# A change to a kernel

A Trainium2 kernel in Tile for eight cores. Each change is traced through the code before it is run; then its result is given, and at the end why.

## The inputs

From the reference program:

~~~python
D_MODEL = 1024
BATCH = 1
SEQ = 1024
DEPTH = 1
CHUNK = 64
POOL_GROUPS = 4
POOL_WINDOWS = (2, 4, 8, 16)
POOL_WIDTH = D_MODEL // 2
POOL_GROUP_DIM = POOL_WIDTH // POOL_GROUPS
SB_HEAD_DIM = 64
SB_HEADS = D_MODEL // 128
SB_WIDTH = SB_HEADS * SB_HEAD_DIM
SB_BLOCK = 128
MEM_LEN = 256
X_HEADS = 4
X_HEAD_DIM = D_MODEL // 16
X_WIDTH = X_HEADS * X_HEAD_DIM
N_BRANCHES = 3
D_FF = -(-8 * D_MODEL // (3 * 256)) * 256
RMS_EPS = 1e-6
IN_WIDTH = POOL_WIDTH + 3 * SB_WIDTH + X_WIDTH + N_BRANCHES * D_MODEL
kernel_name = "hybrid_pool_stickbreak_memx_block"
_drawn_inputs = setup_float32
def setup_float32(seed: int = 0) -> dict:
    key = jax.random.key(0)
    ks = jax.random.split(key, 20)
    f32 = jnp.float32
    def nrm(k, shape, fan_in):
        return jax.random.normal(k, shape, f32) * (fan_in ** -0.5)
    def gain(k, shape):
        return 1.0 + 0.02 * jax.random.normal(k, shape, f32)
    L = DEPTH
    return {
        "x": jax.random.normal(ks[0], (BATCH, SEQ, D_MODEL), f32),
        "mem": jax.random.normal(ks[1], (BATCH, MEM_LEN, D_MODEL), f32),
        "norm_mix_pre": gain(ks[2], (L, D_MODEL)),
        "w_in": nrm(ks[3], (L, D_MODEL, IN_WIDTH), D_MODEL),
        "w_pool_mix": nrm(ks[4], (L, POOL_GROUPS, POOL_GROUP_DIM, POOL_GROUP_DIM), POOL_GROUP_DIM),
        "pool_scale": gain(ks[5], (L, POOL_WIDTH)),
        "w_pool_o": nrm(ks[6], (L, POOL_WIDTH, D_MODEL), POOL_WIDTH),
        "w_sb_o": nrm(ks[7], (L, SB_WIDTH, D_MODEL), SB_WIDTH),
        "norm_mem": gain(ks[8], (L, D_MODEL)),
        "w_mem_kv": nrm(ks[9], (L, D_MODEL, 2 * X_WIDTH), D_MODEL),
        "w_x_o": nrm(ks[10], (L, X_WIDTH, D_MODEL), X_WIDTH),
        "w_out": nrm(ks[11], (L, D_MODEL, D_MODEL), D_MODEL),
        "norm_mix_post": gain(ks[12], (L, D_MODEL)),
        "norm_ffn_pre": gain(ks[13], (L, D_MODEL)),
        "w_ffn_in": nrm(ks[14], (L, D_MODEL, 2 * D_FF), D_MODEL),
        "w_ffn_out": nrm(ks[15], (L, D_FF, D_MODEL), D_FF),
        "norm_ffn_post": gain(ks[16], (L, D_MODEL)),
    }
def setup_float32(seed=0):
    import zlib
    import numpy as np
    out = dict(_drawn_inputs(seed))
    spreads = {}
    factors = {'norm_mix_pre': 2.971,
     'pool_scale': 11.564,
     'norm_mem': 8.0,
     'norm_mix_post': 3.515,
     'norm_ffn_pre': 3.311,
     'norm_ffn_post': 17.547}
    for name, (base, spread) in spreads.items():
        noise = np.random.default_rng([zlib.crc32(name.encode()), seed]).standard_normal(out[name].shape)
        drawn = base * np.exp(spread * noise) if base else spread * noise
        out[name] = __import__('jax').numpy.asarray(drawn.astype(out[name].dtype))
    for name, factor in factors.items():
        out[name] = (out[name] * factor).astype(out[name].dtype)
    return out
def setup_inputs():
    return {k: jnp.asarray(v).astype(jnp.bfloat16) for k, v in setup_float32(0).items()}
~~~

## The kernel

This version passes the check below.

~~~python
from contextlib import ExitStack
from concourse import mybir, bass
BF = mybir.dt.bfloat16
F32 = mybir.dt.float32
FR = mybir.dt.float32r
A = mybir.ActivationFunctionType
OP = mybir.AluOpType
AX = mybir.AxisListType
G8 = [list(range(8))]
EPS = 1e-6
DFF = 2816
FO = 352
FT = ((0, 128), (128, 128), (256, 96))
def input_shard_spec():
    return {}
def kernel(tc, ins, outs):
    nc = tc.nc
    pid = nc.partition_id()
    x_d, mem_d = ins["x"][0], ins["mem"][0]
    w_in, w_mkv = ins["w_in"][0], ins["w_mem_kv"][0]
    w_fi, w_fo = ins["w_ffn_in"][0], ins["w_ffn_out"][0]
    with ExitStack() as es:
        P = es.enter_context(tc.sbuf_pool(name="p", bufs=1))
        W = es.enter_context(tc.sbuf_pool(name="w", bufs=2))
        PS = es.enter_context(tc.psum_pool(name="ps", bufs=2))
        def bank(name, tag, bufs, shape=(128, 512), dt=F32):
            return PS.tile(list(shape), dt, name=name, tag=tag, bufs=bufs)
        def mm_bank(shape=(128, 512), dt=F32):
            return bank("mm", "mm", 2, shape, dt)
        def z_bank(shape=(128, 512), dt=F32):
            return bank("z", "z", 4, shape, dt)
        def acc_bank(shape=(128, 512), dt=F32):
            return bank("acc", "acc", 2, shape, dt)
        def kview(ap):
            return ap.rearrange("(k p) n -> p k n", p=128)
        ld = nc.sync.dma_start
        x_all = P.tile([128, 8, 1024], BF, name="x_all", tag="xa")
        early = P.tile([128, 8192], BF, name="early", tag="e16")
        def eview(i, n, pat, **kw):
            return early[:, i:i + n].rearrange(pat, **kw)
        wqk = eview(0, 1024, "p (k n) -> p k n", k=8)
        wvp = eview(1024, 1024, "p (k n) -> p k n", k=8)
        nT = eview(2048, 1024, "p (k w f) -> p k w f", k=8, w=2)
        xp = eview(3072, 1024, "p (h m) -> p h m", h=4)
        xpT = eview(4096, 1024, "p (h m) -> p h m", h=8)
        wmT = eview(5120, 512, "p (g m) -> p g m", g=4)
        wps = eview(5632, 512, "p (g m) -> p g m", g=4)
        wpo = eview(6144, 512, "p (g m) -> p g m", g=4)
        wmix = eview(6656, 512, "p (g m) -> p g m", g=4)
        gcol = P.tile([128, 8], BF, name="gcol")
        def ldx(t):
            ld(out=x_all[:, t, :], in_=x_d[t * 128:(t + 1) * 128, :])
        ldx(0)
        ldx(1)
        nc.scalar.dma_start(out=gcol[:], in_=ins["norm_mix_pre"][0].rearrange("(k p) -> p k", p=128))
        ldx(2)
        ldx(3)
        for j in range(2):
            ld(out=wqk[:, :, j * 64:(j + 1) * 64], in_=kview(w_in[:, bass.ds(512 + j * 512 + pid * 64, 64)]))
        ldx(4)
        ldx(5)
        ld(out=wvp[:, :, 0:64], in_=kview(w_in[:, bass.ds(1536 + pid * 64, 64)]))
        ld(out=wvp[:, :, 64:128], in_=kview(w_in[:, bass.ds(pid * 64, 64)]))
        ldx(6)
        ldx(7)
        memb = P.tile([128, 2, 2, 1024], BF, name="memb", tag="t2")
        mem_t, mn = memb[:, 0], memb[:, 1]
        ld(out=mem_t, in_=mem_d.rearrange("(t p) d -> p t d", p=128))
        gmem = P.tile([128, 8], BF, name="gmem")
        ld(out=gmem[:], in_=ins["norm_mem"][0].rearrange("(k p) -> p k", p=128))
        wt1 = P.tile([128, 8, 768], BF, name="wt1", tag="t1")
        wmkv, wxq = wt1[:, :, 0:512], wt1[:, :, 512:768]
        ld(out=wmkv, in_=kview(w_mkv))
        wg = P.tile([128, 8, 3, 128], BF, name="wg")
        for b in range(3):
            ld(out=wg[:, :, b, :], in_=kview(w_in[:, bass.ds(2304 + b * 1024 + pid * 128, 128)]))
        ld(out=wxq, in_=kview(w_in[:, 2048:2304]))
        ld(out=wmix[:], in_=ins["w_pool_mix"][0].rearrange("g c d -> c g d"))
        pscol = P.tile([128, 4], BF, name="pscol")
        ld(out=pscol[:], in_=ins["pool_scale"][0].rearrange("(k p) -> p k", p=128))
        ld(out=wpo[:], in_=kview(ins["w_pool_o"][0][:, bass.ds(pid * 128, 128)]))
        wxo = P.tile([128, 2, 128], BF, name="wxo")
        ld(out=wxo[:], in_=kview(ins["w_x_o"][0][:, bass.ds(pid * 128, 128)]))
        wsb = P.tile([128, 4, 128], BF, name="wsb")
        for r in range(8):
            ld(out=wsb[r * 16:(r + 1) * 16, :, :], in_=ins["w_sb_o"][0][r * 64:(r + 1) * 64, bass.ds(pid * 128, 128)].rearrange("(c p) n -> p c n", p=16))
        g2col = P.tile([128, 8], BF, name="g2col")
        ld(out=g2col[:], in_=ins["norm_ffn_pre"][0].rearrange("(k p) -> p k", p=128))
        gpost = P.tile([128, 512], BF, name="gpost")
        gfin = P.tile([128, 512], BF, name="gfin")
        xres = [P.tile([128, 512], BF, name=f"xres{w}") for w in range(2)]
        for h in range(2):
            hp, hc = slice(h * 64, h * 64 + 64), slice(h * 512, h * 512 + 512)
            ld(out=gpost[hp, :], in_=ins["norm_mix_post"][0][hc].unsqueeze(0).broadcast_to([64, 512]))
            ld(out=gfin[hp, :], in_=ins["norm_ffn_post"][0][hc].unsqueeze(0).broadcast_to([64, 512]))
            for w in range(2):
                ld(out=xres[w][hp, :], in_=x_d[bass.ds(w * 512 + pid * 64, 64), hc])
        dummy = P.tile([128, 1], F32, name="dummy")
        nc.gpsimd.memset(dummy[:], 0.5)
        dout = P.tile([128, 1], F32, name="dout")
        nc.scalar.activation(dout[:], dummy[:], A.Softplus)
        idf = P.tile([128, 128], F32, name="idf")
        nc.gpsimd.memset(idf[:], 1.0)
        nc.gpsimd.affine_select(out=idf[:], in_=idf[:], pattern=[[1, 128]], compare_op=OP.is_equal, fill=0.0, base=0, channel_multiplier=-1)
        idb = P.tile([128, 128], BF, name="idb")
        nc.vector.tensor_copy(idb[:], idf[:])
        onesf = P.tile([128, 128], F32, name="onesf")
        nc.gpsimd.memset(onesf[:], 1.0)
        onesr = P.tile([128, 128], FR, name="onesr")
        nc.vector.tensor_copy(onesr[:], onesf[:])
        nonesr = P.tile([128, 128], FR, name="nonesr")
        nc.vector.tensor_scalar_mul(nonesr[:], onesf[:], -1.0)
        trif = P.tile([128, 128], F32, name="trif")
        nc.gpsimd.memset(trif[:], -1.0)
        nc.gpsimd.affine_select(out=trif[:], in_=trif[:], pattern=[[-1, 128]], compare_op=OP.is_ge, fill=0.0, base=0, channel_multiplier=1)
        ntri = P.tile([128, 128], FR, name="ntri")
        nc.vector.tensor_copy(ntri[:], trif[:])
        maskneg = P.tile([128, 128], BF, name="maskneg")
        nc.gpsimd.memset(maskneg[:], 0.0)
        nc.gpsimd.affine_select(out=maskneg[:], in_=maskneg[:], pattern=[[1, 128]], compare_op=OP.is_gt, fill=-1e30, base=0, channel_multiplier=-1)
        pair = P.tile([128, 128], F32, name="pair")
        nc.vector.tensor_scalar_mul(pair[:], idf[:], 1.0 / 1024)
        nc.vector.tensor_scalar_mul(pair[:, 0:64], idf[:, 0:64], 1.0 / 1024)
        pairx = P.tile([128, 128], F32, name="pairx")
        nc.gpsimd.memset(pairx[:], 0.0)
        for b0 in (64, -64):
            nc.gpsimd.affine_select(out=pairx[:], in_=pairx[:], pattern=[[1, 128]], compare_op=OP.not_equal, fill=1.0 / 1024, base=b0, channel_multiplier=-1)
        nc.vector.tensor_tensor(pair[:], pair[:], pairx[:], OP.add)
        nhalf = P.tile([128, 8], F32, name="nhalf")
        nc.gpsimd.memset(nhalf[:], -0.5)
        wtab = P.tile([128, 8], F32, name="wtab")
        for r in range(8):
            nc.gpsimd.memset(wtab[:, r:r + 1], float(2 << (r // 2)))
        wcol = P.tile([128, 2], F32, name="wcol")
        nc.vector.tensor_copy(wcol[:, 0:1], wtab[:, bass.ds(pid, 1)])
        nc.vector.reciprocal(wcol[:, 1:2], wcol[:, 0:1])
        dif = P.tile([128, 128], F32, name="dif")
        nc.gpsimd.iota(dif[:], pattern=[[1, 128]], base=0, channel_multiplier=-1, allow_small_or_imprecise_dtypes=True)
        tp1 = P.tile([128, 128], F32, name="tp1")
        nc.gpsimd.iota(tp1[:], pattern=[[1, 128]], base=1, channel_multiplier=0, allow_small_or_imprecise_dtypes=True)
        pm = P.tile([128, 128], F32, name="pm")
        nc.vector.tensor_scalar(pm[:], dif[:], wcol[:, 0:1], None, OP.is_lt)
        nc.vector.scalar_tensor_tensor(pm[:], dif[:], 0.0, pm[:], OP.is_ge, OP.mult)
        pmain = P.tile([128, 128], FR, name="pmain")
        nc.vector.scalar_tensor_tensor(pmain[:], pm[:], wcol[:, 1:2], idf[:], OP.mult, OP.subtract)
        nc.vector.tensor_scalar(tp1[:], tp1[:], wcol[:, 0:1], None, OP.min)
        nc.vector.reciprocal(tp1[:], tp1[:])
        nc.vector.tensor_tensor(tp1[:], pm[:], tp1[:], OP.mult)
        pfirst = P.tile([128, 128], FR, name="pfirst")
        nc.vector.tensor_tensor(pfirst[:], tp1[:], idf[:], OP.subtract)
        nc.vector.tensor_scalar(pm[:, 0:16], dif[:, 0:16], 128.0, wcol[:, 0:1], OP.add, OP.is_lt)
        pprev = P.tile([128, 16], FR, name="pprev")
        nc.vector.tensor_scalar(pprev[:], pm[:, 0:16], wcol[:, 1:2], None, OP.mult)
        xT = P.tile([128, 8, 1024], BF, name="xT", tag="xT")
        rbc = P.tile([128, 1024], F32, name="rbc")
        r_col = P.tile([128, 8], F32, name="r_col")
        ss = P.tile([128, 8], F32, name="ss")
        def stat(t, eng):
            junk = W.tile([128, 1024], BF, name="junk" + eng, bufs=1)
            if eng == "a":
                nc.scalar.activation(junk[:], x_all[:, t, :], A.Square, accum_out=ss[:, t:t + 1])
            else:
                nc.vector.scalar_tensor_tensor(junk[:], x_all[:, t, :], 1.0, x_all[:, t, :], OP.mult, OP.mult, accum_out=ss[:, t:t + 1])
        tps = {}
        def trans(w, t):
            if t == 0:
                tps[w] = [z_bank((128, 2, 512), BF) for _ in range(4)]
            for k in range(8):
                nc.tensor.transpose(tps[w][k // 2][:, k % 2, t * 128:(t + 1) * 128], x_all[:, w * 4 + t, k * 128:(k + 1) * 128], idb[:])
        def evac(w):
            for k in range(8):
                o = xT[:, k, w * 512:(w + 1) * 512]
                i = tps[w][k // 2][:, k % 2, :]
                if k % 8 in (1, 4, 6):
                    nc.scalar.activation(o, i, A.Copy, scale=gcolf[:, k:k + 1])
                else:
                    nc.vector.tensor_scalar_mul(o, i, gcolf[:, k:k + 1])
        def rstd_w(w):
            s4 = slice(w * 4, w * 4 + 4)
            nc.gpsimd.tensor_scalar(r_col[:, s4], ss[:, s4], 1.0 / 1024, EPS, OP.mult, OP.add)
            nc.gpsimd.tensor_tensor(r_col[:, s4], r_col[:, s4], nhalf[:, 0:4], OP.pow)
            rps = acc_bank()
            for t in range(4):
                dg = W.tile([128, 128], FR, name="dg")
                nc.vector.tensor_scalar_mul(dg[:], idf[:], r_col[:, w * 4 + t:w * 4 + t + 1])
                nc.tensor.matmul(rps[:, t * 128:(t + 1) * 128], lhsT=onesr[:], rhs=dg[:], start=True, stop=True)
            nc.vector.tensor_copy(rbc[:, w * 512:(w + 1) * 512], rps[:])
        qT = P.tile([64, 1024], FR, name="qT", tag="k0")
        kT = P.tile([64, 1024], FR, name="kT", tag="k1")
        V = P.tile([128, 8, 64], BF, name="V")
        pin = P.tile([128, 8, 64], FR, name="pin")
        ws = [slice(0, 512), slice(512, 1024)]
        def qk_mm(w):
            qk = mm_bank()
            for k in range(8):
                nc.tensor.matmul(qk[:], lhsT=wqk[:, k, :], rhs=xT[:, k, ws[w]], start=(k == 0), stop=(k == 7))
            return qk
        def qk_ev(w, qk):
            nc.vector.scalar_tensor_tensor(qT[:, ws[w]], qk[0:64, :], 0.125, rbc[0:64, ws[w]], OP.mult, OP.mult)
            nc.vector.tensor_tensor(kT[:, ws[w]], qk[64:128, :], rbc[64:128, ws[w]], OP.mult)
        def vp(w):
            vps = mm_bank((128, 4, 128))
            for t in range(4):
                for k in range(8):
                    nc.tensor.matmul(vps[:, t, :], lhsT=xT[:, k, w * 512 + t * 128:w * 512 + (t + 1) * 128], rhs=wvp[:, k, :], start=(k == 0), stop=(k == 7))
            rb = r_col[:, w * 4:w * 4 + 4].unsqueeze(2).broadcast_to([128, 4, 64])
            nc.vector.tensor_tensor(V[:, w * 4:w * 4 + 4, :], vps[:, :, 0:64], rb, OP.mult)
            nc.vector.tensor_tensor(pin[:, w * 4:w * 4 + 4, :], vps[:, :, 64:128], rb, OP.mult)
        gcolf = P.tile([128, 8], F32, name="gcolf")
        nc.vector.tensor_copy(gcolf[:], gcol[:])
        stat(0, "a")
        stat(1, "v")
        for t in range(4):
            trans(0, t)
        evac(0)
        stat(2, "a")
        stat(3, "v")
        trans(1, 0)
        trans(1, 1)
        qkA = qk_mm(0)
        rstd_w(0)
        qk_ev(0, qkA)
        stat(4, "a")
        trans(1, 2)
        trans(1, 3)
        vp(0)
        evac(1)
        stat(5, "v")
        stat(6, "a")
        stat(7, "v")
        wo = P.tile([128, 8, 1024], BF, name="wo", tag="xa")
        for kk in range(2):
            ld(out=wo[:, 4 * kk:4 * kk + 4, :], in_=kview(ins["w_out"][0][kk * 512:(kk + 1) * 512, :]))
        def z_into(ps, j, i):
            off = max(0, i * 128 - j * 512)
            nc.tensor.matmul(ps[:, off:512], lhsT=kT[:, i * 128:(i + 1) * 128], rhs=qT[:, j * 512 + off:(j + 1) * 512], start=True, stop=True)
            if i >= 4 * j:
                nc.tensor.matmul(ps[:, off:off + 128], lhsT=idb[:], rhs=maskneg[:], start=False, stop=True, skip_group_check=True)
            return off
        sp = {}
        sp_all = P.tile([128, 4608], FR, name="sp_all", tag="sp")
        spo = [0]
        def phase1(j, i):
            zp = z_bank()
            off = z_into(zp, j, i)
            s = sp_all[:, spo[0]:spo[0] + 512 - off]
            spo[0] += 512 - off
            nc.scalar.activation(s, zp[:, off:], A.Softplus)
            sp[j, i] = s
        oT = [P.tile([64, 512], BF, name=f"oT{j}") for j in range(2)]
        S = {}
        ops = {}
        def phase2_pre(j, i):
            top = 4 * j + 3
            pp = z_bank()
            off = z_into(pp, j, i)
            if i < top:
                nc.tensor.matmul(pp[:, off:], lhsT=nonesr[:], rhs=S[j][:, off:], start=False, stop=True, skip_group_check=True)
            nc.tensor.matmul(pp[:, off:], lhsT=ntri[:], rhs=sp[j, i], start=False, stop=True, skip_group_check=True)
            at = W.tile([128, 512], BF, name="at", bufs=3)
            nc.scalar.activation(at[:, off:], pp[:, off:], A.Exp)
            if i > 0:
                cur = P.tile([128, 512], FR, name=f"S{j}{i}", tag="S", bufs=2)
                noff = max(0, (i - 1) * 128 - j * 512)
                if noff < off:
                    nc.vector.memset(cur[:, noff:off].bitcast(F32), 0.0)
                if i == top:
                    nc.vector.tensor_copy(cur[:, off:], sp[j, i])
                else:
                    nc.vector.tensor_tensor(cur[:, off:], S[j][:, off:], sp[j, i], OP.add)
                S[j] = cur
            return at, off
        def phase2_av(j, i, at, off):
            top = 4 * j + 3
            if i == top:
                ops[j] = acc_bank((64, 512))
            nc.tensor.matmul(ops[j][:, off:], lhsT=V[:, i, :], rhs=at[:, off:], start=(i == top), stop=True, skip_group_check=True)
            if i == 0:
                nc.vector.tensor_copy(oT[j][:], ops[j][:])
        def gather(outp, inp, **kw):
            with tc.collective(replica_groups=G8, shared_outs=[outp], sems=1) as cc:
                (rs,) = cc.sems
                cc.remote_dma_broadcast_einops(outp, inp, remote_sem=rs, **kw)
                cc.wait_inc(rs, 16, acquire=[outp])
        mss = P.tile([128, 2], F32, name="mss")
        memT = P.tile([128, 8, 256], BF, name="memT", tag="k2")
        mr = P.tile([128, 2], F32, name="mr")
        mkT = P.tile([128, 2, 256], BF, name="mkT")
        mv = P.tile([128, 2, 256], BF, name="mv")
        def mem_stat():
            for t in range(2):
                junk = W.tile([128, 1024], BF, name="junkv", bufs=1)
                nc.vector.scalar_tensor_tensor(junk[:], mem_t[:, t, :], 1.0, mem_t[:, t, :], OP.mult, OP.mult, accum_out=mss[:, t:t + 1])
            nc.gpsimd.tensor_scalar(mr[:], mss[:], 1.0 / 1024, EPS, OP.mult, OP.add)
            nc.gpsimd.tensor_tensor(mr[:], mr[:], nhalf[:, 0:2], OP.pow)
            for t in range(2):
                nc.vector.tensor_scalar_mul(mn[:, t, :], mem_t[:, t, :], mr[:, t:t + 1])
        def mem_trans(t):
            tp = mm_bank((128, 8, 128), BF)
            for k in range(8):
                nc.tensor.transpose(tp[:, k, :], mn[:, t, k * 128:(k + 1) * 128], idb[:])
            nc.vector.tensor_tensor(memT[:, :, t * 128:(t + 1) * 128], tp[:], gmem[:].unsqueeze(2).broadcast_to([128, 8, 128]), OP.mult)
        def mem_k():
            ps = mm_bank((128, 2, 256))
            for c in range(2):
                for k in range(8):
                    nc.tensor.matmul(ps[:, c, :], lhsT=wmkv[:, k, c * 128:(c + 1) * 128], rhs=memT[:, k, :], start=(k == 0), stop=(k == 7))
            nc.vector.tensor_scalar_mul(mkT[:], ps[:], 0.125)
        def mem_v():
            ps = mm_bank((128, 2, 256))
            for c in range(2):
                for k in range(8):
                    nc.tensor.matmul(ps[:, c, :], lhsT=memT[:, k, c * 128:(c + 1) * 128], rhs=wmkv[:, k, 256:512], start=(k == 0), stop=(k == 7))
            nc.vector.tensor_copy(mv[:], ps[:])
        xqT = P.tile([128, 2, 128], BF, name="xqT")
        def own_rows():
            xv = xT[:].rearrange("p k (w f) -> p k w f", w=2)
            rv = rbc[:].rearrange("p (w f) -> p w f", w=2)
            for w in range(2):
                nc.vector.tensor_tensor(nT[:, :, w, :], xv[:, :, w, bass.ds(pid * 64, 64)], rv[:, w, bass.ds(pid * 64, 64)].unsqueeze(1).broadcast_to([128, 8, 64]), OP.mult)
        def xq():
            ps = mm_bank((128, 2, 128))
            for c in range(2):
                for k in range(8):
                    nc.tensor.matmul(ps[:, c, :], lhsT=wxq[:, k, c * 128:(c + 1) * 128], rhs=nT[:, k].rearrange("p w f -> p (w f)"), start=(k == 0), stop=(k == 7))
            nc.vector.tensor_copy(xqT[:], ps[:])
        xmax = P.tile([128, 4], F32, name="xmax")
        xsum = P.tile([128, 4], F32, name="xsum")
        xoT = P.tile([128, 2, 2, 64], BF, name="xoT")
        def x_soft(c):
            scs = []
            for e in range(2):
                sc = mm_bank((128, 256))
                ep = slice(e * 64, e * 64 + 64)
                nc.tensor.matmul(sc[:], lhsT=xqT[ep, c, :], rhs=mkT[ep, c, :], start=True, stop=True)
                scs.append(sc)
            for e in range(2):
                h = 2 * c + e
                nc.vector.reduce_max(xmax[:, h:h + 1], scs[e][:], axis=AX.X, negate=True)
                nc.scalar.activation(xp[:, h, :], scs[e][:], A.Exp, bias=xmax[:, h:h + 1], accum_out=xsum[:, h:h + 1])
        def x_tr():
            nc.vector.reciprocal(xsum[:], xsum[:])
            for h in range(4):
                nc.vector.tensor_scalar_mul(xp[:, h, :], xp[:, h, :], xsum[:, h:h + 1])
            tp = mm_bank((128, 8, 128), BF)
            for h in range(4):
                for m in range(2):
                    nc.tensor.transpose(tp[:, h * 2 + m, :], xp[:, h, m * 128:(m + 1) * 128], idb[:])
            nc.vector.tensor_copy(xpT[:], tp[:])
        xall = P.tile([128, 8, 2, 2, 64], BF, name="xall", tag="k3")
        def x_av():
            for c in range(2):
                pso = [mm_bank((128, 128)) for _ in range(2)]
                for e in range(2):
                    h = 2 * c + e
                    ep = slice(e * 64, e * 64 + 64)
                    for m in range(2):
                        nc.tensor.matmul(pso[e][ep, :], lhsT=mv[:, m, h * 64:(h + 1) * 64], rhs=xpT[:, h * 2 + m, :], start=(m == 0), stop=(m == 1))
                    nc.vector.tensor_copy(xoT[ep, :, c, :], pso[e][ep, :].rearrange("p (w f) -> p w f", w=2))
            gather(xall[:].rearrange("p r w c f -> p r (w c f)"), xoT[:].rearrange("p w c f -> p (w c f)"), repeat="R p x -> S p R x")
        mixT = P.tile([64, 1024], BF, name="mixT")
        om = P.tile([128, 2, 4, 512], BF, name="om", tag="t3")
        mixall = [om[:, 0], om[:, 0]]
        oall = [om[:, 1], om[:, 1]]
        def pool_mix(w):
            ps = mm_bank((64, 512))
            for t in range(4):
                tt = w * 4 + t
                nc.tensor.matmul(ps[:, t * 128:(t + 1) * 128], lhsT=pin[:, tt, :], rhs=(pfirst if tt == 0 else pmain)[:], start=True, stop=True)
                if tt > 0:
                    nc.tensor.matmul(ps[:, t * 128:t * 128 + 16], lhsT=pin[:, tt - 1, :], rhs=pprev[:], start=False, stop=True, skip_group_check=True)
            nc.vector.tensor_copy(mixT[:, ws[w]], ps[:])
            gather(mixall[w], mixT[:, ws[w]], repeat="R (c p) f -> S (R p) c f", sizes=dict(c=4, p=16))
        wpf = P.tile([128, 4, 128], BF, name="wpf")
        def fuse_pool():
            nc.vector.tensor_tensor(wps[:], wpo[:], pscol[:].unsqueeze(2).broadcast_to([128, 4, 128]), OP.mult)
            tp = mm_bank((128, 4, 128), BF)
            for g in range(4):
                nc.tensor.transpose(tp[:, g, :], wmix[:, g, :], idb[:])
            for g in range(4):
                nc.vector.tensor_copy(wmT[:, g].rearrange("d (c l p) -> d l c p", c=4, l=2), tp[:, g].rearrange("d (l c p) -> d l c p", l=2, c=4))
        def fuse_pool2():
            ps = mm_bank((128, 4, 128))
            for c in range(4):
                for g in range(4):
                    nc.tensor.matmul(ps[g * 32:(g + 1) * 32, c, :], lhsT=wmT[:, g, c * 32:(c + 1) * 32], rhs=wps[:, g, :], start=True, stop=True, tile_position=(0, g * 32))
            nc.vector.tensor_copy(wpf[:], ps[:])
        gpre = {}
        th = {}
        def gate(w, b):
            ps = mm_bank()
            for k in range(8):
                nc.tensor.matmul(ps[:], lhsT=wg[:, k, b, :], rhs=xT[:, k, ws[w]], start=(k == 0), stop=(k == 7))
            g = P.tile([128, 512], F32, name=f"gpre{w}{b}", tag="gpre", bufs=2)
            nc.vector.tensor_tensor(g[:], ps[:], rbc[:, ws[w]], OP.mult)
            gpre[w, b] = g
        def gate_act(w, b):
            t = P.tile([128, 512], BF, name=f"th{w}{b}", tag="th", bufs=3)
            nc.scalar.activation(t[:], gpre[w, b][:], A.Tanh, scale=0.5)
            th[w, b] = t
        mg = [P.tile([128, 512], BF, name=f"mg{w}") for w in range(2)]
        mgall = [P.tile([128, 8, 64], BF, name=f"mgall{w}") for w in range(2)]
        def branch(w, b):
            ps = mm_bank()
            if b == 0:
                for c in range(4):
                    nc.tensor.matmul(ps[:], lhsT=wpf[:, c, :], rhs=mixall[w][:, c, :], start=(c == 0), stop=(c == 3))
            elif b == 1:
                for c in range(4):
                    nc.tensor.matmul(ps[:], lhsT=wsb[:, c, :], rhs=oall[w][:, c, :], start=(c == 0), stop=(c == 3))
            else:
                for c in range(2):
                    nc.tensor.matmul(ps[:], lhsT=wxo[:, c, :], rhs=xall[:, :, w, c, :], start=(c == 0), stop=(c == 1))
            t = W.tile([128, 512], F32, name="br", bufs=3)
            nc.vector.scalar_tensor_tensor(t[:], th[w, b][:], 1.0, ps[:], OP.add, OP.mult)
            return t
        def merge(w):
            t0 = branch(w, 0)
            t2 = branch(w, 2)
            nc.vector.tensor_tensor(t0[:], t0[:], t2[:], OP.add)
            t1 = branch(w, 1)
            nc.vector.tensor_tensor(mg[w][:], t0[:], t1[:], OP.add)
            gather(mgall[w][:], mg[w][:], rearrange="R p (S f) -> S p R f", sizes=dict(S=8))
        def rstd(ss_, eps, name):
            ps = mm_bank((128, 512))
            nc.tensor.matmul(ps[:, 0:1], lhsT=pair[:], rhs=ss_[:], start=True, stop=True)
            r = W.tile([128, 1], F32, name=name)
            nc.vector.tensor_scalar(r[:], ps[:, 0:1], eps, None, OP.add)
            nc.gpsimd.tensor_tensor(r[:], r[:], nhalf[:, 0:1], OP.pow)
            return r
        hres = [P.tile([128, 512], F32, name=f"hres{w}") for w in range(2)]
        n2o = [P.tile([128, 8, 64], BF, name=f"n2o{w}") for w in range(2)]
        n2all = [None, None]
        def post_norm(ps, resid, dst, gain, eps):
            s = W.tile([128, 1], F32, name="pns")
            junk = W.tile([128, 512], BF, name="junk5", bufs=1)
            nc.scalar.activation(junk[:], ps[:], A.Square, accum_out=s[:])
            r = rstd(s, eps, "pnr")
            t = W.tile([128, 512], F32, name="pnt", bufs=1)
            nc.vector.scalar_tensor_tensor(t[:], ps[:], r[:], gain[:], OP.mult, OP.mult)
            nc.vector.tensor_tensor(dst[:], t[:], resid[:], OP.add)
        yw = {}
        def w_out(w):
            yw[w] = acc_bank()
            for k in range(8):
                for h in range(2):
                    nc.tensor.matmul(yw[w][h * 64:h * 64 + 64, :], lhsT=mgall[w][:, k, :], rhs=wo[:, k, h * 512:(h + 1) * 512], start=(k == 0), stop=(k == 7))
        def chain(w):
            post_norm(yw[w], xres[w], hres[w], gpost, 4 * EPS)
            s = W.tile([128, 1], F32, name="pns")
            junk = W.tile([128, 512], BF, name="junk5", bufs=1)
            nc.scalar.activation(junk[:], hres[w][:], A.Square, accum_out=s[:])
            r = rstd(s, EPS, "r2")
            n2 = W.tile([128, 512], BF, name="n2")
            nc.vector.tensor_scalar_mul(n2[:], hres[w][:], r[:])
            tp = mm_bank((128, 4, 2, 64), BF)
            for j in range(4):
                nc.tensor.transpose(tp[:, j].rearrange("p h r -> p (h r)"), n2[:, j * 128:(j + 1) * 128], idb[:])
            nc.vector.tensor_tensor(n2o[w][:].rearrange("p (h j) r -> p j h r", h=2), tp[:], g2col[:].rearrange("p (h j) -> p j h", h=2).unsqueeze(3).broadcast_to([128, 4, 2, 64]), OP.mult)
            n2all[w] = P.tile([128, 8, 512], BF, name=f"n2all{w}", tag=f"t{w + 2}")
            gather(n2all[w][:], n2o[w][:].rearrange("p k f -> p (k f)"), repeat="R p x -> S p R x")
        aT, aall = [], []
        def alloc_a():
            for w in range(2):
                aT.append(P.tile([128, 8, 3, 64], BF, name=f"aT{w}", tag=f"k{w}"))
                aall.append(P.tile([128, 8, 3, 64], BF, name=f"aall{w}", tag=f"k{w + 2}"))
                nc.gpsimd.memset(aT[w][96:128, :, 2, :], 0.0)
        fov = w_fo.rearrange("(r f) n -> f r n", r=8)
        wfo = [None] * 3
        wfl = []
        def load_wfi():
            t = P.tile([128, 8, 2, FO], BF, name="wfi", tag="t1")
            for u in range(2):
                ld(out=t[:, :, u, :], in_=kview(w_fi[:, bass.ds(u * DFF + pid * FO, FO)]))
            wfl.append(t)
        def load_wfo(j, tag):
            f0, fm = FT[j]
            wfo[j] = P.tile([128, 8, 1024], BF, name=f"wfo{j}", tag=tag)
            for q in range(2):
                ld(out=wfo[j][0:fm, q * 4:q * 4 + 4, :], in_=fov[f0:f0 + fm, q * 4:q * 4 + 4])
        def ffn_in(w, j):
            wfi = wfl[0]
            f0, fm = FT[j]
            ps = []
            for u in range(2):
                p = z_bank()
                for k in range(8):
                    nc.tensor.matmul(p[0:fm, :], lhsT=wfi[:, k, u, f0:f0 + fm], rhs=n2all[w][:, :, k * 64:(k + 1) * 64], start=(k == 0), stop=(k == 7))
                ps.append(p)
            sg = W.tile([128, 512], F32, name="sg")
            nc.scalar.activation(sg[0:fm, :], ps[0][0:fm, :], A.Silu)
            nc.vector.tensor_tensor(aT[w][0:fm, :, j, :], sg[0:fm, :].rearrange("p (s f) -> p s f", s=8), ps[1][0:fm, :].rearrange("p (s f) -> p s f", s=8), OP.mult)
        def ffn_send(w):
            gather(aall[w][:].rearrange("p r j f -> p r (j f)"), aT[w][:].rearrange("p s j f -> p s (j f)"), rearrange="R p S x -> S p R x")
        def ffn_out(w):
            y = acc_bank()
            n = 0
            for j, (f0, fm) in enumerate(FT):
                for r in range(8):
                    for h in range(2):
                        nc.tensor.matmul(y[h * 64:h * 64 + 64, :], lhsT=aall[w][0:fm, r, j, :], rhs=wfo[j][0:fm, r, h * 512:(h + 1) * 512], start=(n == 0), stop=(n == 23))
                    n += 1
            return y
        def final(w, y):
            res = P.tile([128, 512], BF, name=f"res{w}")
            post_norm(y, hres[w], res, gfin, EPS)
            gather(ev[:, w], res[:], repeat="R p x -> S p R x")
            for h in range(2):
                nc.sync.dma_start(out=outs[0][0][w * 512:(w + 1) * 512, h * 512:(h + 1) * 512].rearrange("(q r) n -> r q n", q=8), in_=ev[h * 64:h * 64 + 64, w])
        for i in range(3, -1, -1):
            phase1(0, i)
        qkB = qk_mm(1)
        rstd_w(1)
        qk_ev(1, qkB)
        vp(1)
        phase1(1, 7)
        phase1(1, 6)
        mem_stat()
        pool_mix(0)
        phase1(1, 5)
        mem_trans(0)
        phase1(1, 4)
        mem_trans(1)
        own_rows()
        phase1(1, 3)
        gate(0, 0)
        phase1(1, 2)
        mem_k()
        phase1(1, 1)
        mem_v()
        phase1(1, 0)
        xq()
        fuse_pool()
        fillers = {
            (0, 3): [lambda: gate(0, 1), lambda: gate_act(0, 0)],
            (0, 2): [lambda: x_soft(0)],
            (0, 1): [lambda: x_soft(1), lambda: fuse_pool2()],
            (0, 0): [lambda: gate_act(0, 1), lambda: gate(0, 2)],
        }
        queue = [(0, i) for i in range(3, -1, -1)] + [(1, i) for i in range(7, -1, -1)]
        fillers[1, 7] = [x_tr, lambda: gate_act(0, 2)]
        fillers[1, 6] = [x_av]
        fillers[1, 5] = [lambda: load_wfo(1, "e16"), load_wfi]
        fillers[1, 3] = [lambda: merge(0)]
        fillers[1, 2] = [lambda: gate(1, 0), lambda: pool_mix(1)]
        pend = None
        for (j, i) in queue:
            cur = (j, i) + phase2_pre(j, i)
            for f in fillers.get((j, i), []):
                f()
            if pend is not None:
                phase2_av(*pend)
                if pend[0:2] == (0, 0):
                    gather(oall[0], oT[0][:], repeat="R (c p) f -> S (R p) c f", sizes=dict(c=4, p=16))
            pend = cur
        w_out(0)
        phase2_av(*pend)
        gather(oall[1], oT[1][:], repeat="R (c p) f -> S (R p) c f", sizes=dict(c=4, p=16))
        load_wfo(2, "sp")
        gate_act(1, 0)
        gate(1, 1)
        gate_act(1, 1)
        chain(0)
        gate(1, 2)
        gate_act(1, 2)
        merge(1)
        load_wfo(0, "xT")
        alloc_a()
        ffn_in(0, 0)
        w_out(1)
        ev = P.tile([128, 2, 8, 512], BF, name="ev", tag="xa")
        ffn_in(0, 1)
        chain(1)
        ffn_in(0, 2)
        ffn_send(0)
        for j in range(3):
            ffn_in(1, j)
        ffn_send(1)
        y0 = ffn_out(0)
        final(0, y0)
        y1 = ffn_out(1)
        final(1, y1)
~~~

## The check

Each version is built for the chip and then run in the instruction-level simulator with its race detector on. The run must end, and the outputs must be finite and agree with the reference within bounds. A version can fail by a data race, a semaphore race, a deadlock, NaN or inf, wrong values, a read of memory that it has not written, or a refusal by the build. The simulator fills memory that was never written with NaN and refuses most reads of bytes that still belong to an earlier tile. Tile gives a tile its slot at its first write; tiles of one tag take their slots in the order in which the code first writes them, while other ready work may be reordered; a deadlock over slots is found when the kernel is built. The race detector takes semaphore waits and drains, with what follows from them, as order. Queue order serves between TensorE's matmuls and transposes, except in the row-tile case below; on another engine it does not order a compute instruction's write after an earlier compute instruction's read, whatever the distance. It also counts as data races, when nothing orders them, two engines on one PSUM bank and 32-partition quadrant, reads included; two matmuls from different row tiles of one tiling mode into one bank and quadrant; and two Pool instructions in which different Q7 cores both read or both write the same 16 partitions, the cores being counted from each operand's start partition. A wait on an engine's compute instruction covers its earlier compute instructions. Most reads of SBUF or PSUM bytes last written under another tensor's name are refused, padding included.

## Change 1, to the kernel above

~~~diff
--- before.py
+++ after.py
@@ -50,11 +50,9 @@
         gcol = P.tile([128, 8], BF, name="gcol")
         def ldx(t):
             ld(out=x_all[:, t, :], in_=x_d[t * 128:(t + 1) * 128, :])
-        ldx(0)
-        ldx(1)
+        for t in range(4):
+            ldx(t)
         nc.scalar.dma_start(out=gcol[:], in_=ins["norm_mix_pre"][0].rearrange("(k p) -> p k", p=128))
-        ldx(2)
-        ldx(3)
         for j in range(2):
             ld(out=wqk[:, :, j * 64:(j + 1) * 64], in_=kview(w_in[:, bass.ds(512 + j * 512 + pid * 64, 64)]))
         ldx(4)
@@ -95,62 +93,70 @@
             ld(out=gfin[hp, :], in_=ins["norm_ffn_post"][0][hc].unsqueeze(0).broadcast_to([64, 512]))
             for w in range(2):
                 ld(out=xres[w][hp, :], in_=x_d[bass.ds(w * 512 + pid * 64, 64), hc])
+        idf = P.tile([128, 128], F32, name="idf")
+        idb = P.tile([128, 128], BF, name="idb")
+        wmat = P.tile([128, 512], BF, name="wmat")
         dummy = P.tile([128, 1], F32, name="dummy")
-        nc.gpsimd.memset(dummy[:], 0.5)
         dout = P.tile([128, 1], F32, name="dout")
+        gcolf = P.tile([128, 8], F32, name="gcolf")
+        onesf = P.tile([128, 128], F32, name="onesf")
+        trif = P.tile([128, 128], F32, name="trif")
+        nhalf = P.tile([128, 8], F32, name="nhalf")
+        maskneg = P.tile([128, 128], BF, name="maskneg")
+        pairx = P.tile([128, 128], F32, name="pairx")
+        wtab = P.tile([128, 8], F32, name="wtab")
+        dif = P.tile([128, 128], F32, name="dif")
+        tp1 = P.tile([128, 128], F32, name="tp1")
+        onesr = P.tile([128, 128], FR, name="onesr")
+        nonesr = P.tile([128, 128], FR, name="nonesr")
+        ntri = P.tile([128, 128], FR, name="ntri")
+        pair = P.tile([128, 128], F32, name="pair")
+        wcol = P.tile([128, 2], F32, name="wcol")
+        pm = P.tile([128, 128], F32, name="pm")
+        pmain = P.tile([128, 128], FR, name="pmain")
+        pfirst = P.tile([128, 128], FR, name="pfirst")
+        pprev = P.tile([128, 16], FR, name="pprev")
+        nc.vector.memset(dummy[:], 0.5)
+        nc.vector.memset(wmat[:], 0.0)
+        nc.vector.memset(onesf[:], 1.0)
         nc.scalar.activation(dout[:], dummy[:], A.Softplus)
-        idf = P.tile([128, 128], F32, name="idf")
+        nc.gpsimd.memset(idb[:], 1.0)
+        nc.gpsimd.affine_select(out=idb[:], in_=idb[:], pattern=[[1, 128]], compare_op=OP.is_equal, fill=0.0, base=0, channel_multiplier=-1)
         nc.gpsimd.memset(idf[:], 1.0)
         nc.gpsimd.affine_select(out=idf[:], in_=idf[:], pattern=[[1, 128]], compare_op=OP.is_equal, fill=0.0, base=0, channel_multiplier=-1)
-        idb = P.tile([128, 128], BF, name="idb")
-        nc.vector.tensor_copy(idb[:], idf[:])
-        onesf = P.tile([128, 128], F32, name="onesf")
-        nc.gpsimd.memset(onesf[:], 1.0)
-        onesr = P.tile([128, 128], FR, name="onesr")
+        nc.gpsimd.memset(nhalf[:], -0.5)
         nc.vector.tensor_copy(onesr[:], onesf[:])
-        nonesr = P.tile([128, 128], FR, name="nonesr")
         nc.vector.tensor_scalar_mul(nonesr[:], onesf[:], -1.0)
-        trif = P.tile([128, 128], F32, name="trif")
         nc.gpsimd.memset(trif[:], -1.0)
         nc.gpsimd.affine_select(out=trif[:], in_=trif[:], pattern=[[-1, 128]], compare_op=OP.is_ge, fill=0.0, base=0, channel_multiplier=1)
-        ntri = P.tile([128, 128], FR, name="ntri")
-        nc.vector.tensor_copy(ntri[:], trif[:])
-        maskneg = P.tile([128, 128], BF, name="maskneg")
         nc.gpsimd.memset(maskneg[:], 0.0)
         nc.gpsimd.affine_select(out=maskneg[:], in_=maskneg[:], pattern=[[1, 128]], compare_op=OP.is_gt, fill=-1e30, base=0, channel_multiplier=-1)
-        pair = P.tile([128, 128], F32, name="pair")
-        nc.vector.tensor_scalar_mul(pair[:], idf[:], 1.0 / 1024)
-        nc.vector.tensor_scalar_mul(pair[:, 0:64], idf[:, 0:64], 1.0 / 1024)
-        pairx = P.tile([128, 128], F32, name="pairx")
         nc.gpsimd.memset(pairx[:], 0.0)
-        for b0 in (64, -64):
+        for b0 in (0, 64, -64):
             nc.gpsimd.affine_select(out=pairx[:], in_=pairx[:], pattern=[[1, 128]], compare_op=OP.not_equal, fill=1.0 / 1024, base=b0, channel_multiplier=-1)
-        nc.vector.tensor_tensor(pair[:], pair[:], pairx[:], OP.add)
-        nhalf = P.tile([128, 8], F32, name="nhalf")
-        nc.gpsimd.memset(nhalf[:], -0.5)
-        wtab = P.tile([128, 8], F32, name="wtab")
-        for r in range(8):
-            nc.gpsimd.memset(wtab[:, r:r + 1], float(2 << (r // 2)))
-        wcol = P.tile([128, 2], F32, name="wcol")
-        nc.vector.tensor_copy(wcol[:, 0:1], wtab[:, bass.ds(pid, 1)])
-        nc.vector.reciprocal(wcol[:, 1:2], wcol[:, 0:1])
-        dif = P.tile([128, 128], F32, name="dif")
+        for r in range(4):
+            nc.gpsimd.memset(wtab[:, 2 * r:2 * r + 2], float(2 << r))
         nc.gpsimd.iota(dif[:], pattern=[[1, 128]], base=0, channel_multiplier=-1, allow_small_or_imprecise_dtypes=True)
-        tp1 = P.tile([128, 128], F32, name="tp1")
         nc.gpsimd.iota(tp1[:], pattern=[[1, 128]], base=1, channel_multiplier=0, allow_small_or_imprecise_dtypes=True)
-        pm = P.tile([128, 128], F32, name="pm")
-        nc.vector.tensor_scalar(pm[:], dif[:], wcol[:, 0:1], None, OP.is_lt)
-        nc.vector.scalar_tensor_tensor(pm[:], dif[:], 0.0, pm[:], OP.is_ge, OP.mult)
-        pmain = P.tile([128, 128], FR, name="pmain")
-        nc.vector.scalar_tensor_tensor(pmain[:], pm[:], wcol[:, 1:2], idf[:], OP.mult, OP.subtract)
-        nc.vector.tensor_scalar(tp1[:], tp1[:], wcol[:, 0:1], None, OP.min)
-        nc.vector.reciprocal(tp1[:], tp1[:])
-        nc.vector.tensor_tensor(tp1[:], pm[:], tp1[:], OP.mult)
-        pfirst = P.tile([128, 128], FR, name="pfirst")
-        nc.vector.tensor_tensor(pfirst[:], tp1[:], idf[:], OP.subtract)
-        nc.vector.tensor_scalar(pm[:, 0:16], dif[:, 0:16], 128.0, wcol[:, 0:1], OP.add, OP.is_lt)
-        pprev = P.tile([128, 16], FR, name="pprev")
-        nc.vector.tensor_scalar(pprev[:], pm[:, 0:16], wcol[:, 1:2], None, OP.mult)
+        def consts2():
+            nc.vector.tensor_copy(ntri[:], trif[:])
+            nc.vector.tensor_copy(pair[:], pairx[:])
+        def consts3():
+            nc.vector.tensor_copy(wcol[:, 0:1], wtab[:, bass.ds(pid, 1)])
+            nc.vector.reciprocal(wcol[:, 1:2], wcol[:, 0:1])
+            nc.vector.tensor_scalar(pm[:], dif[:], wcol[:, 0:1], None, OP.is_lt)
+            nc.vector.scalar_tensor_tensor(pm[:], dif[:], 0.0, pm[:], OP.is_ge, OP.mult)
+            nc.vector.scalar_tensor_tensor(pmain[:], pm[:], wcol[:, 1:2], idf[:], OP.mult, OP.subtract)
+            nc.vector.tensor_scalar(tp1[:], tp1[:], wcol[:, 0:1], None, OP.min)
+            nc.vector.reciprocal(tp1[:], tp1[:])
+            nc.vector.tensor_tensor(tp1[:], pm[:], tp1[:], OP.mult)
+            nc.vector.tensor_tensor(pfirst[:], tp1[:], idf[:], OP.subtract)
+            nc.vector.tensor_scalar(pm[:, 0:16], dif[:, 0:16], 128.0, wcol[:, 0:1], OP.add, OP.is_lt)
+            nc.vector.tensor_scalar(pprev[:], pm[:, 0:16], wcol[:, 1:2], None, OP.mult)
+        def warm(n):
+            ps = mm_bank()
+            for _ in range(n):
+                nc.tensor.matmul(ps[:], lhsT=wmat[:, 0:128], rhs=wmat[:], start=True, stop=True)
         xT = P.tile([128, 8, 1024], BF, name="xT", tag="xT")
         rbc = P.tile([128, 1024], F32, name="rbc")
         r_col = P.tile([128, 8], F32, name="r_col")
@@ -206,31 +212,12 @@
             rb = r_col[:, w * 4:w * 4 + 4].unsqueeze(2).broadcast_to([128, 4, 64])
             nc.vector.tensor_tensor(V[:, w * 4:w * 4 + 4, :], vps[:, :, 0:64], rb, OP.mult)
             nc.vector.tensor_tensor(pin[:, w * 4:w * 4 + 4, :], vps[:, :, 64:128], rb, OP.mult)
-        gcolf = P.tile([128, 8], F32, name="gcolf")
-        nc.vector.tensor_copy(gcolf[:], gcol[:])
-        stat(0, "a")
-        stat(1, "v")
-        for t in range(4):
-            trans(0, t)
-        evac(0)
-        stat(2, "a")
-        stat(3, "v")
-        trans(1, 0)
-        trans(1, 1)
-        qkA = qk_mm(0)
-        rstd_w(0)
-        qk_ev(0, qkA)
-        stat(4, "a")
-        trans(1, 2)
-        trans(1, 3)
-        vp(0)
-        evac(1)
-        stat(5, "v")
-        stat(6, "a")
-        stat(7, "v")
-        wo = P.tile([128, 8, 1024], BF, name="wo", tag="xa")
-        for kk in range(2):
-            ld(out=wo[:, 4 * kk:4 * kk + 4, :], in_=kview(ins["w_out"][0][kk * 512:(kk + 1) * 512, :]))
+        wol = []
+        def load_wo():
+            t = P.tile([128, 8, 1024], BF, name="wo", tag="xa")
+            for kk in range(2):
+                ld(out=t[:, 4 * kk:4 * kk + 4, :], in_=kview(ins["w_out"][0][kk * 512:(kk + 1) * 512, :]))
+            wol.append(t)
         def z_into(ps, j, i):
             off = max(0, i * 128 - j * 512)
             nc.tensor.matmul(ps[:, off:512], lhsT=kT[:, i * 128:(i + 1) * 128], rhs=qT[:, j * 512 + off:(j + 1) * 512], start=True, stop=True)
@@ -444,7 +431,7 @@
             yw[w] = acc_bank()
             for k in range(8):
                 for h in range(2):
-                    nc.tensor.matmul(yw[w][h * 64:h * 64 + 64, :], lhsT=mgall[w][:, k, :], rhs=wo[:, k, h * 512:(h + 1) * 512], start=(k == 0), stop=(k == 7))
+                    nc.tensor.matmul(yw[w][h * 64:h * 64 + 64, :], lhsT=mgall[w][:, k, :], rhs=wol[0][:, k, h * 512:(h + 1) * 512], start=(k == 0), stop=(k == 7))
         def chain(w):
             post_norm(yw[w], xres[w], hres[w], gpost, 4 * EPS)
             s = W.tile([128, 1], F32, name="pns")
@@ -507,76 +494,105 @@
             gather(ev[:, w], res[:], repeat="R p x -> S p R x")
             for h in range(2):
                 nc.sync.dma_start(out=outs[0][0][w * 512:(w + 1) * 512, h * 512:(h + 1) * 512].rearrange("(q r) n -> r q n", q=8), in_=ev[h * 64:h * 64 + 64, w])
-        for i in range(3, -1, -1):
-            phase1(0, i)
-        qkB = qk_mm(1)
-        rstd_w(1)
-        qk_ev(1, qkB)
-        vp(1)
-        phase1(1, 7)
-        phase1(1, 6)
-        mem_stat()
-        pool_mix(0)
-        phase1(1, 5)
-        mem_trans(0)
-        phase1(1, 4)
-        mem_trans(1)
-        own_rows()
-        phase1(1, 3)
-        gate(0, 0)
-        phase1(1, 2)
-        mem_k()
-        phase1(1, 1)
-        mem_v()
-        phase1(1, 0)
-        xq()
-        fuse_pool()
-        fillers = {
-            (0, 3): [lambda: gate(0, 1), lambda: gate_act(0, 0)],
-            (0, 2): [lambda: x_soft(0)],
-            (0, 1): [lambda: x_soft(1), lambda: fuse_pool2()],
-            (0, 0): [lambda: gate_act(0, 1), lambda: gate(0, 2)],
-        }
-        queue = [(0, i) for i in range(3, -1, -1)] + [(1, i) for i in range(7, -1, -1)]
-        fillers[1, 7] = [x_tr, lambda: gate_act(0, 2)]
-        fillers[1, 6] = [x_av]
-        fillers[1, 5] = [lambda: load_wfo(1, "e16"), load_wfi]
-        fillers[1, 3] = [lambda: merge(0)]
-        fillers[1, 2] = [lambda: gate(1, 0), lambda: pool_mix(1)]
-        pend = None
-        for (j, i) in queue:
-            cur = (j, i) + phase2_pre(j, i)
-            for f in fillers.get((j, i), []):
-                f()
-            if pend is not None:
-                phase2_av(*pend)
-                if pend[0:2] == (0, 0):
-                    gather(oall[0], oT[0][:], repeat="R (c p) f -> S (R p) c f", sizes=dict(c=4, p=16))
-            pend = cur
-        w_out(0)
-        phase2_av(*pend)
-        gather(oall[1], oT[1][:], repeat="R (c p) f -> S (R p) c f", sizes=dict(c=4, p=16))
-        load_wfo(2, "sp")
-        gate_act(1, 0)
-        gate(1, 1)
-        gate_act(1, 1)
-        chain(0)
-        gate(1, 2)
-        gate_act(1, 2)
-        merge(1)
-        load_wfo(0, "xT")
-        alloc_a()
-        ffn_in(0, 0)
-        w_out(1)
-        ev = P.tile([128, 2, 8, 512], BF, name="ev", tag="xa")
-        ffn_in(0, 1)
-        chain(1)
-        ffn_in(0, 2)
-        ffn_send(0)
-        for j in range(3):
-            ffn_in(1, j)
-        ffn_send(1)
-        y0 = ffn_out(0)
-        final(0, y0)
-        y1 = ffn_out(1)
-        final(1, y1)
+        E_ = mybir.EngineType
+        with tc.manual_schedule(engines={E_.PE, E_.DVE, E_.Activation, E_.SP}):
+            warm(8)
+            stat(0, "a")
+            stat(1, "v")
+            for t in range(4):
+                trans(0, t)
+            stat(2, "a")
+            nc.vector.tensor_copy(gcolf[:], gcol[:])
+            stat(3, "v")
+            evac(0)
+            qkA = qk_mm(0)
+            rstd_w(0)
+            qk_ev(0, qkA)
+            consts2()
+            trans(1, 0)
+            trans(1, 1)
+            stat(4, "a")
+            stat(5, "v")
+            phase1(0, 3)
+            phase1(0, 2)
+            trans(1, 2)
+            trans(1, 3)
+            stat(6, "a")
+            stat(7, "v")
+            load_wo()
+            evac(1)
+            vp(0)
+            qkB = qk_mm(1)
+            phase1(0, 1)
+            phase1(0, 0)
+            rstd_w(1)
+            qk_ev(1, qkB)
+            vp(1)
+            phase1(1, 7)
+            phase1(1, 6)
+            consts3()
+            mem_stat()
+            pool_mix(0)
+            phase1(1, 5)
+            mem_trans(0)
+            phase1(1, 4)
+            mem_trans(1)
+            own_rows()
+            phase1(1, 3)
+            gate(0, 0)
+            phase1(1, 2)
+            mem_k()
+            phase1(1, 1)
+            mem_v()
+            phase1(1, 0)
+            xq()
+            fuse_pool()
+            fillers = {
+                (0, 3): [lambda: gate(0, 1), lambda: gate_act(0, 0)],
+                (0, 2): [lambda: x_soft(0)],
+                (0, 1): [lambda: x_soft(1), lambda: fuse_pool2()],
+                (0, 0): [lambda: gate_act(0, 1), lambda: gate(0, 2)],
+            }
+            queue = [(0, i) for i in range(3, -1, -1)] + [(1, i) for i in range(7, -1, -1)]
+            fillers[1, 7] = [x_tr, lambda: gate_act(0, 2)]
+            fillers[1, 6] = [x_av]
+            fillers[1, 5] = [lambda: load_wfo(1, "e16"), load_wfi]
+            fillers[1, 3] = [lambda: merge(0)]
+            fillers[1, 2] = [lambda: gate(1, 0), lambda: pool_mix(1)]
+            pend = None
+            for (j, i) in queue:
+                cur = (j, i) + phase2_pre(j, i)
+                for f in fillers.get((j, i), []):
+                    f()
+                if pend is not None:
+                    phase2_av(*pend)
+                    if pend[0:2] == (0, 0):
+                        gather(oall[0], oT[0][:], repeat="R (c p) f -> S (R p) c f", sizes=dict(c=4, p=16))
+                pend = cur
+            w_out(0)
+            phase2_av(*pend)
+            gather(oall[1], oT[1][:], repeat="R (c p) f -> S (R p) c f", sizes=dict(c=4, p=16))
+            load_wfo(2, "sp")
+            gate_act(1, 0)
+            gate(1, 1)
+            gate_act(1, 1)
+            chain(0)
+            gate(1, 2)
+            gate_act(1, 2)
+            merge(1)
+            load_wfo(0, "xT")
+            alloc_a()
+            ffn_in(0, 0)
+            w_out(1)
+            ev = P.tile([128, 2, 8, 512], BF, name="ev", tag="xa")
+            ffn_in(0, 1)
+            chain(1)
+            ffn_in(0, 2)
+            ffn_send(0)
+            for j in range(3):
+                ffn_in(1, j)
+            ffn_send(1)
+            y0 = ffn_out(0)
+            final(0, y0)
+            y1 = ffn_out(1)
+            final(1, y1)
~~~

### Trace

1. Hunks in order.
 - ldx: x tiles 0 to 3 are loaded first, then gcol on the ScalarE queue. It touches x_all slices and gcol.
 - Constants: tiles are named early. wmat is new (128x512 bf16, 1 KiB per partition). idb is now built by Pool, pairx gets the diagonal b0=0, and wtab is filled by four two-column memsets. consts2, consts3 and warm become functions.
 - Early block removed: the stat, trans, evac, qk_mm(0), vp(0) and wo load calls move later. wo becomes wol[0] through load_wo (tag "xa").
 - w_out reads wol[0].
 - Body: everything now runs in `tc.manual_schedule(engines={E_.PE, E_.DVE, E_.Activation, E_.SP})`, with phase1(0,3) and phase1(0,2) placed between trans(1,1) and trans(1,2), and phase1(0,1), phase1(0,0) placed after qk_mm(1). It touches the PSUM tags "mm", "z", "acc".

2. ldx: x_all[:, 0..3] are written by the loop before any stat or trans is issued. gcol is written on ScalarE's queue and read by `nc.vector.tensor_copy(gcolf[:], gcol[:])`, a tracked dependency. Nothing changes in value.

3. idb: does bf16 hold the identity? memset 1.0, then affine_select with is_equal and fill 0.0: 0 and 1 are exact in bf16. Both run on Pool over the same SBUF partitions, so each core rereads only its own 16. The transposes read idb after them by dependency. Closed.

4. pair: before, it was idf/1024 plus pairx at offsets +64 and -64. Now pairx fills 1/1024 wherever base + j - p equals 0 for base 0, 64 and -64, and `nc.vector.tensor_copy(pair[:], pairx[:])` copies it. At p=70 the columns set are 70 (base 0), 6 (base 64) and 134 (base -64, absent). At p=3 they are 3 and 67. The matrix is the same.

5. wtab: old column r held 2 << (r//2), giving 2,2,4,4,8,8,16,16. The new `memset(wtab[:, 2*r:2*r+2], 2 << r)` for r=0..3 gives the same row.

6. Constant readers. onesr and nonesr are written on VectorE before the block, and rstd_w(0) reads onesr. ntri is written in consts2 and read first in phase2_pre, far later. pair is read first in chain(0). wcol, pmain, pfirst and pprev are written in consts3, which stands just before mem_stat and pool_mix(0). gcolf is copied before evac(0), its first reader. No reader comes before its writer.

7. warm(8): `ps = mm_bank()` takes one "mm" slot, 512 fp32 = 2048 bytes = one bank. The operands are wmat[:, 0:128] and wmat (bf16, zeroed by VectorE), each matmul with start=True. Nothing reads ps, and the next uses of its slot are by PE in queue order. It is legal, and costs time only.

8. Space: summed roughly, the SBUF tiles come to about 190 KiB against the ≈208 KiB that the Trainium skill gives as usable ("SBUF — State Buffer"). The 1 KiB of wmat does not approach the limit.

9. PSUM: mm 2, z 4, acc 2 make 8 banks, all the banks there are. tps tiles are (128, 2, 512) bf16 = 2048 bytes, one bank each. The "z" tag is therefore exactly filled by one tps window.

10. The "z" slots, walked in code order.
 - trans(0,0): `tps[w] = [z_bank((128, 2, 512), BF) for _ in range(4)]`; the k=0..7 transposes write tps[0][0..3], taking slots 0 to 3.
 - trans(0,1) to trans(0,3) write the other columns. evac(0) then reads all four on ScalarE and VectorE, and the slots are free after that.
 - qk_mm(0) uses "mm", rstd_w(0) uses "acc".
 - trans(1,0): four new z tiles. Its k loop runs k//2 = 0,0,1,1,2,2,3,3, so all four are first written here, and all four slots are taken again.
 - trans(1,1): columns 128 to 255 of the same tiles.
 - phase1(0,3): `zp = z_bank()` followed by z_into's matmul, a fifth z tile while four are live.

11. Can phase1(0,3) get a slot? A slot is freed when all accessors of its tile are done. The readers of tps[1] are in evac(1), `i = tps[w][k // 2][:, k % 2, :]`, which takes all 512 columns. Columns 256 to 511 are written by trans(1,2) and trans(1,3). So the first slot is released only after evac(1), and evac(1) needs trans(1,3).

12. Where is trans(1,2) relative to phase1(0,3) on PE? The lines read `phase1(0, 3)`, `phase1(0, 2)`, `trans(1, 2)`, `trans(1, 3)`, and then `evac(1)`. PE is in the set given to manual_schedule, so its instructions keep code order: the phase1(0,3) matmul stands ahead of trans(1,2). PE cannot go past it. The cycle is: matmul of phase1(0,3) waits for a release of tps[1], which waits for evac(1), which waits for trans(1,2) and trans(1,3), which wait behind that matmul on PE.

13. Would another schedule escape? In the version before, trans(1,2), trans(1,3) and evac(1) all stood ahead of phase1(0,3), so the slot came free by itself. There, too, the scheduler could hoist ready transposes. Here that freedom is withdrawn for PE. The body of manual_schedule is not printed; its name and engine set say code order. If it only advised, the transposes could go first, since they need no new slot.

14. Could tps[1] release sooner? No earlier reader exists, and a release tied to a subset of accessors would leave trans(1,2) writing freed bytes, which is no better. The dict tps holds the tiles and nothing drops them.

15. The rest, briefly. load_wo stands after stat(7) and trans(1,3), the last readers of x_all, so the "xa" reuse alone is sound. In vp(0), qk_mm(1) and vp(1) the "mm" tiles are drained by VectorE instructions that follow in code: vp(0) is drained before qkB is, and qkB before vp(1) is. phase1(0,1) and phase1(0,0) take z tiles after evac(1), so they are free of the cycle. x_soft holds two "mm" tiles, read at once.

16. Weighing. The values of the moved constants agree, and the new operands are legal. One fault stands, in step 12: five z tiles demanded of four slots, with the transposes that the release waits for behind the demander on the same in-order engine. It holds on every schedule that keeps PE order, and it is met when the build allocates slots, before any simulation. The forecast is a deadlock found at build; the remaining doubt is only how strictly manual_schedule keeps the order.

Verdict before the run: it deadlocks (chance of passing: 4 in 100).

### Result

The version deadlocked.

~~~text
concourse.bass_interp.DeadlockException: Deadlock detected!
Tile aT0_1062 (needed by I-1064, InstMemset from kernel.py::454) is waiting for a slot of tag 'k0' of pool 'p' (bufs=1); all of that tag's slots are held by qT_226.
Tile aT1_1065 (needed by I-1067, InstMemset from kernel.py::454) is waiting for a slot of tag 'k1' of pool 'p' (bufs=1); all of that tag's slots are held by kT_227.
Tile z_371 (needed by I-372, InstMatmult from kernel.py::223) is waiting for a slot of tag 'z' (without tag= or offset=, a tile's tag is its name) of pool 'ps' (bufs=4); all of that tag's slots are held by z_347, z_348, z_349, z_350.
Tile wo_399 (needed by I-400, InstDMACopy from kernel.py::219) is waiting for a slot of tag 'xa' of pool 'p' (bufs=1); all of that tag's slots are held by x_all_110.
If the tiles on a line above must be live at the same time, raise bufs= for their tag or give some of them another tag.
Core 0, ins I-373, InstMatmult from kernel.py::225 deadlocked waiting for instruction I-372, InstMatmult from kernel.py::223 to start in instruction I-373
Core 0, ins I-374, InstActivation from kernel.py::235 deadlocked waiting for instruction I-373, InstMatmult from kernel.py::225 to complete in instruction I-374
Core 0, ins I-376, InstMatmult from kernel.py::223 deadlocked waiting for instruction I-373, InstMatmult from kernel.py::225 to start in instruction I-376
Core 0, ins I-376, InstMatmult from kernel.py::223 deadlocked waiting for instruction I-372, InstMatmult from kernel.py::223 to start in instruction I-376
Core 0, ins I-377, InstMatmult from kernel.py::225 deadlocked waiting for instruction I-372, InstMatmult from kernel.py::223 to start in instruction I-377
Core 0, ins I-378, InstActivation from kernel.py::235 deadlocked waiting for instruction I-376, InstMatmult from kernel.py::223 to complete in instruction I-378
[cut]
~~~

## Trying a fix

Step 12 found this fault: z_371, needed by matmul I-372, is phase1(0,3)'s bank, and z_347 to z_350 are the tps[1] tiles. A repair must put evac(1) ahead of phase1(0,3) and phase1(0,2), both fresh claimants; more z banks would exceed PSUM's eight.

~~~diff
--- before.py
+++ after.py
@@ -514,6 +514,4 @@
             stat(4, "a")
             stat(5, "v")
-            phase1(0, 3)
-            phase1(0, 2)
             trans(1, 2)
             trans(1, 3)
@@ -522,4 +520,6 @@
             load_wo()
             evac(1)
+            phase1(0, 3)
+            phase1(0, 2)
             vp(0)
             qkB = qk_mm(1)
~~~

The remaining tps[1] transposes and their evac(1) readers now precede every phase1 bank request, so the z slots can come free; x_all's release for wo follows. The move adds no tile and leaves mm and acc demand unchanged. Later mm, S, gpre and th reuse also follows its readers in code order. The main risk is a hidden scheduling or collective fault later in the manual block, which the first deadlock never let the check reach. Chance of passing: 85 in 100.

The patched version passed the check.

The pass, in the simulator and not on a chip, confirms the slot cycle and that it hid no second failure. The patch removes the cycle itself. It gives up the two early Softplus tiles ahead of the rest of window 1's transposes. The sentence above that a repair "must put evac(1) ahead" is too narrow: `phase1(0, 3)` and `phase1(0, 2)` could also stand before `trans(1, 0)`.

## Why change 1 failed

The rule comes from the message and the code: on an engine kept in code order, a tile may not claim a slot whose release needs an instruction that stands behind the claimant. In the earlier kernel `trans(1, 2)`, `trans(1, 3)` and `evac(1)` all stood ahead of `phase1(0, 3)`. The waits on x_all, qT and kT were consequences: they went away with the "z" cycle.

On a chip. The build stops while the instructions are being ordered, so no program exists and nothing reaches a chip.

The trace in hindsight. Steps 10 to 12 decided it, with the correct slot count and cycle. Step 12 rested on the unprinted body of `manual_schedule`, and step 13 left open whether it only advised; the deadlock, and the pass of the patched version once the lines were reordered, bear out that PE order was kept. Step 8's "about 190 KiB" was a rough total; added up with each tag at its largest tile, the SBUF tiles come to about 191 KiB per partition, so the step holds. Step 15's claim that load_wo is sound "alone" holds too: the patched version leaves it after `stat(7)` and passes.

To carry over. When work is reordered under a fixed engine order, count the live tiles of each tag at every new claim, and check that neither the instructions that release a slot nor any that they wait for stand behind the claimant on its engine. Here the releasing reads in `evac(1)` run on ScalarE and VectorE, and it is the transposes they wait for that stood behind on PE.
